# A change to a kernel

A Trainium2 kernel in raw Bass. Each change is traced through the code before it is run; then its result is given, and at the end why.

## The inputs

From the reference program:

~~~python
D_MODEL = 1024
BATCH = 1
SEQ = 1024
DEPTH = 1
DEC_BATCH = 8
DEC_SEQ = 1
PAST_LEN = 1024
PAGE_SIZE = 128
MIX_WIDTH = D_MODEL
FOX_HEADS = 8
FOX_HEAD_DIM = 64
FOX_WIDTH = FOX_HEADS * FOX_HEAD_DIM
GDN_HEADS = 4
GDN_HEAD_DIM = 128
GDN_WIDTH = GDN_HEADS * GDN_HEAD_DIM
GDN_CONV = 4
GDN_CHUNK = 64
FFN_DIM = 2816
FFN_CONV = 3
Q_BLOCK = 128
EPS = 1e-6
NEG_BIG = -1e30
FORGET_BIAS_INIT = 2.0
IN_SECTIONS = (FOX_WIDTH, FOX_WIDTH, FOX_WIDTH, FOX_HEADS,
               GDN_WIDTH, GDN_WIDTH, GDN_WIDTH, GDN_HEADS, GDN_HEADS, GDN_WIDTH)
IN_WIDTH = sum(IN_SECTIONS)
SPLIT_POINTS = tuple(sum(IN_SECTIONS[:i + 1]) for i in range(len(IN_SECTIONS) - 1))
GDN_QKV_SPLIT = (GDN_WIDTH, 2 * GDN_WIDTH)
kernel_name = 'fox_gdn_parallel_heads_convffn_step'
~~~

The reference program's inputs, by name, type and shape:

~~~text
x_prompt: float32 [1, 1024, 1024]
x_sample: float32 [8, 1, 1024]
cache_k: float32 [1, 80, 128, 8, 64]
cache_v: float32 [1, 80, 128, 8, 64]
cache_logf: float32 [1, 80, 128, 8]
state_gdn: float32 [1, 8, 4, 128, 128]
state_gdn_conv: float32 [1, 8, 3, 1536]
state_ffn_conv: float32 [1, 8, 2, 2816]
page_table: int32 [8, 8]
norm_mix: float32 [1, 1024]
w_in: float32 [1, 1024, 3600]
b_forget: float32 [1, 8]
gdn_a_log: float32 [1, 4]
gdn_dt_bias: float32 [1, 4]
w_gdn_conv: float32 [1, 4, 1536]
gdn_out_norm: float32 [1, 128]
w_out: float32 [1, 1024, 1024]
norm_ffn: float32 [1, 1024]
w_up: float32 [1, 1024, 5632]
w_ffn_conv: float32 [1, 3, 2816]
b_ffn_conv: float32 [1, 2816]
w_down: float32 [1, 2816, 1024]
norm_final: float32 [1024]
~~~

## The kernel

This version passes the check below. Parts that the changes do not touch are left out, as marked.

~~~python
from contextlib import ExitStack
import concourse.bass as bass
from concourse import mybir
ALU = mybir.AluOpType
ACT = mybir.ActivationFunctionType
AX = mybir.AxisListType
F32 = mybir.dt.float32
F32R = mybir.dt.float32r
I32 = mybir.dt.int32
RMAX = bass.bass_isa.ReduceOp.max
ds = bass.ds
P = 128
# ... lines 13 to 17 left out
TOK = SEQ + DEC
GRP = TOK // 3
NG = TOK // GRP
FH, FD = 8, 64
FW = FH * FD
GH, GD = 4, 128
GW = GH * GD
PAGES = 8
TAPS = 4
EXT = (TAPS - 1) + SEQ + TAPS * DEC
CONV = EXT - (TAPS - 1)
# ... lines 29 to 34 left out
NEG_BIG = -1e30
# ... lines 36 to 38 left out
STEPS = 4
# ... lines 40 to 45 left out
class OnChip:
    def __init__(self, sem, mixer_sem, sb, ps, x_dram, mix_dram, gate_dram, gdn_dram, a_dram, t_dram, ident, ones,
                 head_ones, head_rows, row_of, later, causal, level_mask, block_mask, norms, gconv, fconv, out_norm, logf_n,
                 beta_n, gcum_n, page_ids, dec_bias, dec_gates):
        self.sem = sem
# ... lines 51 to 56 left out
        self.gdn_dram = gdn_dram
# ... lines 58 to 83 left out
PAIR = 2
# ... lines 85 to 89 left out
class FirstPair:
    def __init__(self, ahead, sem):
# ... lines 92 to 95 left out
        self.qkv = [take(3 * CONV).rearrange("p (y n) -> p y n", y=3) for _ in range(PAIR)]
        self.gc_row = [take(SEQ) for _ in range(PAIR)]
        self.beta_row = [take(SEQ) for _ in range(PAIR)]
        self.z_silu = [take(TOK) for _ in range(PAIR)]
        self.s_dec = [take(SEQ) for _ in range(PAIR)]
        self.rows_loaded, self.k_loaded, self.v_loaded, self.q_loaded, self.s_loaded, self.z_loaded = (
            [sem(f"g_{n}_loaded{h}") for h in range(PAIR)] for n in ("rows", "k", "v", "q", "s", "z"))
# ... lines 103 to 105 left out
def program(nc, t):
# ... lines 107 to 110 left out
    def mixer_sem(name):
        mixer_sems.append(nc.alloc_semaphore(name))
# ... lines 113 to 119 left out
    with stack:
# ... lines 121 to 124 left out
        gdn_dram = nc.dram_tensor("gdn_scratch", [GH, 4, P, CONV], F32, kind="Internal").ap()
# ... lines 126 to 146 left out
        v = OnChip(sem, mixer_sem, sb, ps, x_dram, mix_dram, gate_dram, gdn_dram, a_dram, t_dram, ident, ones, head_ones, head_rows, row_of,
# ... lines 148 to 151 left out
        first = FirstPair(ahead, sem)
        past_loaded = [mixer_sem("past_loaded_sync"), mixer_sem("past_loaded_gpsimd")]
        with ExitStack() as act_scope:
# ... lines 155 to 159 left out
            with ExitStack() as scope:
                tiles = Tiles(t, v, scope)
# ... lines 162 to 179 left out
def norm_and_gates(nc, t, v, past_loaded, tiles, gate_w):
    with ExitStack() as scope:
# ... lines 182 to 230 left out
        def _(sp):
            sp.dma_start(wg_raw[:, :, 0:FH], w_view[:, :, C_FF:C_FF + FH]).then_inc(wg_loaded, 16)
            sp.dma_start(wg_raw[:, :, FH:], w_view[:, :, C_GA:C_GA + 2 * GH]).then_inc(wg_loaded, 16)
# ... lines 234 to 247 left out
            sp.dma_start(bias[R_A:R_A + GH, :], t["gdn_dt_bias"].rearrange("a h -> h a")).then_inc(b_loaded, 16)
            sp.dma_start(coef[R_A:R_A + GH, :], t["gdn_a_log"].rearrange("a h -> h a")).then_inc(b_loaded, 16)
# ... lines 250 to 394 left out
        def _(dve):
            def copy_out(n):
                dve.wait_ge(x_turned, n + 1)
                width = P if n < NBLK else DEC
                for half in range(2):
                    src = ps[:, 2 * (n % 2) + half].rearrange("p (k t) -> p k t", k=4)[:, :, 0:width]
# ... lines 401 to 436 left out
            dve.tensor_copy(v.gconv[:].rearrange("p k n -> p (k n)"), ps[:, 5, 0:28 * 3 * GH])
# ... lines 438 to 441 left out
            for g in range(NG):
                ins = dve.tensor_scalar(y[:, g * GRP:(g + 1) * GRP], ps[0:GROWS, GATE_BANK[g], 0:GRP], bias[:], sign[:], ALU.add, ALU.mult)
# ... lines 444 to 458 left out
            for r, n in ((R_F, FH), (R_A, GH), (R_B, GH)):
# ... lines 460 to 464 left out
                else:
                    at = 64 if r == R_A else 96
                    out = dsel[r:r + n, at:at + 32].rearrange("p (h b) -> p h b", h=GH)
                    a = g_row.unsqueeze(1).broadcast_to([n, GH, DEC])
                    b = v.ident[r:r + n, r:r + n].unsqueeze(2).broadcast_to([n, GH, DEC])
# ... lines 470 to 484 left out
            for half in range(2):
                rows_n = ps[:, 3 + half, 0:4 * GROWS].rearrange("p (c r) -> p c r", c=4)
                dve.tensor_copy(v.logf_n[:, 4 * half:4 * half + 4, :], rows_n[:, :, R_F:R_F + FH])
                dve.tensor_copy(v.beta_n[:, 4 * half:4 * half + 4, :], rows_n[:, :, R_B:R_B + GH])
            dve.tensor_copy(v.gcum_n[:], ps[:, 5, 0:256].rearrange("p (c r) -> p c r", c=NBLK)[:, :, 0:GH])
            dve.tensor_copy(v.logf_n[0:DEC, NBLK, :], ps[0:DEC, 5, 256 + R_F:256 + R_F + FH]).then_inc(gates_out, 1)
        @block.scalar
        def _(act):
# ... lines 493 to 509 left out
            def upper(r, first=0, end=KC):
                cols = RANGES[r][1]
                for k in range(first, end):
                    act.wait_ge(normed, KC * r + k + 1)
                    act.activation(v.hi[:, k, cols], tmp[:, k % TSLOTS, 0:cols.stop - cols.start], ACT.Copy).then_inc(high, 1)
# ... lines 515 to 521 left out
            for a, n, c in GATE_COLS:
                ins = act.activation(wg_hi[:, :, c:c + n], wg_raw[:, :, a:a + n], ACT.Copy)
            ins.then_inc(wg_split, 1)
            for n in range(NBLK + 1):
# ... lines 526 to 529 left out
                if n == 5:
                    tiles.load(act, 0)
# ... lines 532 to 536 left out
            tiles.split(act, 0)
            factor(2)
            save(1)
            tiles.load(act, 1)
            upper(1)
            tiles.evacuate_fox(act, 0, 0)
            tiles.split(act, 1)
# ... lines 544 to 553 left out
            tiles.evacuate_fox(act, 0, 1)
            act.wait_ge(gate_ready, 1)
            act.activation(gate[R_B:R_B + 32, :], gate[R_B:R_B + 32, :], ACT.Exp).then_inc(beta_ready, 1)
            tiles.evacuate_fox(act, 0, 2)
            for q in range(3, 6):
                tiles.evacuate_fox(act, q // NG, q % NG)
            act.wait_ge(dec_copied, 1)
            act.activation(v.dec_gates[:, 0], v.dec_gates[:, 0], ACT.Exp).then_inc(eg_done, 1)
            for q in range(6, EARLY_PIECES):
                tiles.evacuate_fox(act, q // NG, q % NG, refill=q < EARLY_PIECES - 1)
            act.wait_ge(x_saved, 48)
class Count:
    def __init__(self, sem, per=0):
        self.sem, self.per = sem, per
def need(eng, c, j, n):
    value = j * c.per + n
    if value > 0:
        eng.wait_ge(c.sem, value)
FOX_COL = {"v": C_FV, "k": C_FK, "q": C_FQ}
# ... lines 573 to 598 stand in the diff
    for n in range(3):
        for g in range(NG):
            at["w", n, g] = r
            r += 1
    for j in range(STEPS):
        for slot in range(-1, NBLK):
            for part, pos in enumerate("abc"):
                for n, g in pieces.get((j, slot, pos), ()):
                    at["w", n, g] = r
                    r += 1
                if slot in L2_SLOT:
                    at["l2", j, L2_SLOT.index(slot), part] = r
                    r += 1
            if slot == TAIL_SLOT:
# ... lines 613 to 615 left out
PIECES = piece_places()
RING_AT = ring_counts(PIECES)
def ring_bank(r):
    return r % 2 if r < EARLY_PIECES else 5 + r % 2
class Tiles:
    def __init__(self, t, v, scope):
# ... lines 622 to 625 left out
        self.qT, self.kT, self.vT = (v.sb(n, [P, TOK], F32, scope) for n in ("qT", "kT", "vT"))
# ... lines 627 to 630 left out
        self.piece_done = v.mixer_sem("m_piece_done")
        self.piece_out = v.mixer_sem("m_piece_out")
    def load(self, act, n):
        kind, j = kind_of(n)
        col = (FOX_COL.get(kind) or GDN_COL.get(kind) or 0) + j * P
# ... lines 636 to 638 left out
    def split(self, act, n):
# ... lines 640 to 642 left out
        act.activation(self.w_hi[:, n % 2], self.w_raw[:], ACT.Copy).then_inc(self.w_split_hi, 1)
    def split_lo(self, pool, n):
        pool.wait_ge(self.w_split_hi, n + 1)
        pool.tensor_tensor(self.w_lo[:, n % 2], self.w_raw[:], self.w_hi[:, n % 2].bitcast(F32), ALU.subtract).then_inc(self.w_split_lo, 1)
    def project(self, pe, n, g):
# ... lines 648 to 650 left out
        if r >= 2:
            pe.wait_ge(self.piece_out, r - 1)
        for k in range(KC):
            mm = split_piece(pe, v.ps[:, ring_bank(r), 0:GRP], self.w_hi[:, n % 2, k], self.w_lo[:, n % 2, k],
                             v.hi[:, k, g * GRP:(g + 1) * GRP], v.lo[:, k, g * GRP:(g + 1) * GRP],
                             k, k == 0, k == KC - 1)
        mm.then_inc(self.piece_done, 1)
    def refill(self, act, n, g):
        if n + 2 >= NTILES:
# ... lines 660 to 664 left out
    def evacuate_fox(self, act, n, g, refill=True):
        r = RING_AT["w", n, g]
        dst = {"v": self.vT, "k": self.kT, "q": self.qT}[kind_of(n)[0]]
        act.wait_ge(self.piece_done, r + 1)
        act.activation(dst[:, g * GRP:(g + 1) * GRP], self.v.ps[:, ring_bank(r), 0:GRP], ACT.Copy).then_inc(self.piece_out, 1)
# ... lines 670 to 681 left out
PAST = STEPS * DEC
LAST_WEIGHED = 2
def fox(nc, t, v, tiles, front, first):
    with ExitStack() as scope:
# ... lines 686 to 688 left out
        qT, kT, vT = tiles.qT, tiles.kT, tiles.vT
        def blocks(ap):
            return ap.rearrange("p (c i) -> p c i", i=P)
        ext = sb("gdn_ext", [P, 2, EXT])
# ... lines 693 to 697 left out
        ck_row = sb("ck_row", [P, 2, SEQ])
        diag = front[:, SEQ:SEQ + 4 * P].rearrange("p (a h n) -> p a h n", a=2, h=2)
        prob = sb("prob", [P, 2, 2, SEQ])
        probT = sb("probT", [P, 2, NBLK, P])
        v_past = sb("v_past", [P, 2, PAGES, P])
        v_sum = sb("v_sum", [P, DEC, P])
# ... lines 704 to 709 stand in the diff
        rdiag = blocks(sqr[0:2 * NBLK, 0:SEQ])
        small = sb("fox_small", [P, 812])
        off = [0]
        def sm(n):
            off[0] += n
            assert off[0] <= 812
# ... lines 716 to 727 left out
        def count(name, per):
            return Count(v.mixer_sem("m_" + name), per)
        piece_done, piece_out = tiles.piece_done, tiles.piece_out
        nat_turned, nat_out, nat_stored = count("nat_turned", 1), count("nat_out", 2), count("nat_stored", 64)
        dec_cols, self_done, kv_out = count("dec_cols", 1), count("self_done", 1), count("kv_out", 1)
        q_wide_done, q_wide_out = count("q_wide_done", 1), count("q_wide_out", 2)
        ck_loaded, diag_ready = count("ck_loaded", 16), count("diag_ready", NBLK)
        qk_done, scored = count("qk_done", 2 * NROUND), count("scored", 2 * NROUND)
        expd, p_turned = count("expd", 2 * NBLK), count("p_turned", 2 * NBLK)
        p_out_a, p_out_b = count("p_out_a", COPIES), count("p_out_b", COPIES)
        pv_done, pv_out = count("pv_done", NBLK), count("pv_out", NBLK)
        rinv_ready, r_turned, rdiag_ready = count("rinv_ready", 1), count("r_turned", 1), count("rdiag_ready", 1)
        r_wide, normed, mix_stored = count("r_wide", 1), count("normed", 1), count("mix_stored", 16)
        k_loaded = [count(f"kpast_loaded{i}", 0) for i in range(2)]
        v_loaded = [count(f"vpast_loaded{i}", 0) for i in range(2)]
# ... lines 743 to 752 stand in the diff
        def settle(eng, name):
            eng.sem_inc(passed[name], 1)
        NP_ = t["cache_k"].shape[1]
        def evacuated(eng, kind, j):
            eng.wait_ge(piece_out, RING_AT["w", tile_of(kind, j), NG - 1] + 1)
        block = scope.enter_context(nc.Block())
        @block.sync
        def _(sp):
# ... lines 761 to 766 left out
            def load_past(n, dst, cache, pages, loaded):
                j = n // DEC
                for g, page in enumerate(pages):
# ... lines 770 to 781 left out
                need(sp, normed, j, 1)
                settle(sp, "sp")
                sp.dma_start(v.mix_dram[j][:, 0:SEQ], mix_out).then_inc(mix_stored.sem, 16)
            def store_dec(j):
                need(sp, dec_out, j, 1)
                settle(sp, "sp")
# ... lines 788 to 803 stand in the diff
            for n in range(PAST + DEC):
                j, b = divmod(n, DEC)
                if n < PAST:
                    need(sp, k_used, 0, n - 1)
                    held[n] = pages_of(n)
                    load_k(n, held[n])
                if b == 0 and 0 < j < STEPS:
                    load_ck(j)
                if b == 2 and 0 < j < STEPS:
                    store_mix(j - 1)
                if b == 6 and 0 < j < STEPS:
# ... lines 815 to 820 left out
            sp.wait_ge(mix_stored.sem, 16 * STEPS)
            sp.wait_ge(dec_stored.sem, 16 * STEPS)
        @block.tensor
        def _(pe):
            def project(j, slot, pos):
                for n, g in PIECES.get((j, slot, pos), ()):
                    tiles.project(pe, n, g)
            def l2_sums(j, slot, part):
                if slot not in L2_SLOT:
                    return
                y = L2_SLOT.index(slot)
                r, w = RING_AT["l2", j, y, part], CONV // NG
                need(pe, sq_ready, j, y + 1)
                pe.wait_ge(piece_out, r - 1)
                pe.matmul(ps[:, ring_bank(r), 0:w], v.ones[:], sqr[:, part * w:(part + 1) * w], start=True, stop=True).then_inc(piece_done, 1)
            def turn_tail(j):
                r = RING_AT["tail", j]
                need(pe, conv_done, j, 3)
                pe.wait_ge(piece_out, r - 1)
                for y in range(3):
                    mm = pe.transpose(ps[0:TAPS - 1 + DEC, ring_bank(r), y * P:(y + 1) * P], tail[:, y], v.ident[:])
# ... lines 842 to 884 left out
            def turn_v(j):
                evacuated(pe, "v", j)
                need(pe, scored, j, 0)
                for c in range(NBLK):
                    pe.transpose(ps[:, c // 4, (c % 4) * P:(c % 4 + 1) * P], vT[:, c * P:(c + 1) * P], v.ident[:])
            def turn_k(j):
# ... lines 891 to 893 left out
                mm.then_inc(nat_turned.sem, 1)
            def prologue(j):
                if j < STEPS:
# ... lines 897 to 899 left out
                if j < STEPS:
# ... lines 901 to 905 left out
                if j < STEPS:
# ... lines 907 to 913 left out
                    need(pe, dec_cols, j, 1)
# ... lines 915 to 917 left out
                    pe.transpose(ps[0:DEC, 7, P:2 * P], vT[:, SEQ:TOK], v.ident[:])
# ... lines 919 to 922 left out
                if j:
                    need(pe, rdiag_ready, j - 1, 1)
                    if j < STEPS:
                        need(pe, kv_out, j, 1)
                    need(pe, pv_out, j - 1, NBLK)
                    for half, bank in enumerate((7, 4)):
                        mm = pe.matmul(ps[:, bank, 0:512], v.head_rows[:], rdiag[:, 4 * half:4 * half + 4].rearrange("u c q -> u (c q)"), start=True, stop=True)
                    mm.then_inc(r_wide.sem, 1)
            def slot(j, i):
# ... lines 932 to 949 left out
            for j in range(STEPS + 1):
                prologue(j)
                for i in range(NBLK):
                    if j < STEPS:
                        slot(j, i)
# ... lines 955 to 957 left out
        def _(act):
            def evacuate_gdn(n, g):
                kind, j = kind_of(n)
                r = RING_AT["w", n, g]
                y = GDN_KINDS.index(kind)
                act.wait_ge(piece_done, r + 1)
                if g == 0:
# ... lines 965 to 977 stand in the diff
                    if n_ < GRP:
                        new = e[:, TAPS - 1 + SEQ:].rearrange("p (b i) -> p b i", b=DEC)[:, :, TAPS - 1]
                        ins = act.activation(new, src[:, n_:GRP], ACT.Copy)
                    ins.then_inc(piece_out, 1)
                tiles.refill(act, n, g)
            def pieces_out(j, slot, pos):
                for n, g in PIECES.get((j, slot, pos), ()):
                    if kind_of(n)[0] in FOX_COL:
                        if g == 0:
                            need(act, nat_turned, j, 1)
                            need(act, dec_cols, j, 1)
                            need(act, self_done, j, 1)
                        tiles.evacuate_fox(act, n, g)
                    else:
                        evacuate_gdn(n, g)
            def rstd_out(j, slot, part):
                if slot not in L2_SLOT:
                    return
                y = L2_SLOT.index(slot)
                r, w = RING_AT["l2", j, y, part], CONV // NG
                act.wait_ge(piece_done, r + 1)
                act.activation(sqr[:, part * w:(part + 1) * w], ps[:, ring_bank(r), 0:w], ACT.Copy).then_inc(piece_out, 1)
# ... lines 1000 to 1004 left out
            def store_tail(j):
# ... lines 1006 to 1008 left out
                act.activation(tail_rows[:].rearrange("p y n -> p (y n)"), ps[0:TAPS - 1 + DEC, ring_bank(r), 0:3 * P], ACT.Copy).then_inc(piece_out, 1)
                tp = t["new_gdn_conv_prompt"][0, 0].rearrange("i (y n) -> i y n", y=3)
                ts = t["new_gdn_conv_sample"][0, :, TAPS - 2, :].rearrange("b (y n) -> b y n", y=3)
                act.wait_ge(piece_out, r + 1)
# ... lines 1013 to 1021 left out
            def probs_out(j, i, h):
                n = min(4, i + 1)
                need(act, p_turned, j, 2 * i + h + 1)
                act.activation(probT[:, h, 0:n], ps[:, 2, 0:n * P].rearrange("p (c i) -> p c i", c=n), ACT.Copy).then_inc(p_out_a.sem, 1)
            def values_out(j, i):
# ... lines 1027 to 1029 left out
                act.activation(mix[:, i * P:(i + 1) * P], ps[:, 4, 0:P], ACT.Copy).then_inc(pv_out.sem, 1)
            def tap0(j, y):
                need(act, ctx_in, j, y + 1)
                if y == 0:
                    need(act, nat_stored, j, 64)
                    need(act, y_stored[0], j, 0)
                if y == 1:
                    need(act, y_stored[1], j, 0)
                if y == 2:
                    need(act, y_stored[2], j, 0)
                    need(act, mix_stored, j, 0)
                act.activation(conv[:, y], ext[:, y % 2, 0:CONV], ACT.Copy, scale=conv_j[:, y, 0:1]).then_inc(tap_done.sem, 1)
# ... lines 1042 to 1045 left out
                act.activation(sqr[:], conv[:, y], ACT.Square).then_inc(sq_ready.sem, 1)
            def store_mix(j):
                need(act, normed, j, 1)
                act.dma_start(v.mix_dram[j][:, 0:SEQ], mix_out).then_inc(mix_stored.sem, 16)
            def store_dec(j):
                need(act, dec_out, j, 1)
# ... lines 1052 to 1057 stand in the diff
                act.activation(score[:, b], score[:, b], ACT.Exp).then_inc(dexp.sem, 1)
            def exp_factors(j):
                need(act, fsub_ready, j, 1)
                act.activation(factors, factors, ACT.Exp).then_inc(factors_ready.sem, 1)
            def prologue(j):
                if j:
                    values_out(j - 1, NBLK - 1)
                if j < STEPS:
                    need(act, nat_turned, j, 1)
                    act.activation(v_nat[:, 0:4], ps[:, 0].rearrange("p (c i) -> p c i", c=4), ACT.Copy)
                    need(act, y_stored[0], j, 0)
                    act.activation(k_nat[:, 0:4], ps[:, 2].rearrange("p (c i) -> p c i", c=4), ACT.Copy).then_inc(nat_out.sem, 1)
                    pieces_out(j, -1, "a")
                    need(act, q_wide_done, j, 1)
                    act.activation(q_wide[:, 0:4], ps[:, 2].rearrange("p (c i) -> p c i", c=4), ACT.Copy).then_inc(q_wide_out.sem, 1)
# ... lines 1073 to 1083 left out
                if j:
                    need(act, l2_out, j - 1, 2)
                    store(j - 1, 1, conv[:, 1])
            def slot(j, i):
# ... lines 1088 to 1105 left out
                if i == 3:
                    tap0(j, 2)
                    for y in range(2):
                        need(act, conv_done, j, y + 1)
                        act.activation(conv[:, y], conv[:, y], ACT.Silu)
                    act.drain()
                    square(j, 0)
                rstd_out(j, i, 2)
                if i == TAIL_SLOT:
                    store_tail(j)
# ... lines 1116 to 1133 stand in the diff
                        exp_decode(NBLK * j + i)
                    if j == STEPS and i == 1:
                        store_mix(j - 1)
                    if j and i == 1:
                        exp_factors(j - 1)
            store_dec(STEPS - 1)
            for c in (*y_stored, nat_stored, tail_stored):
                need(act, c, STEPS, 0)
        @block.gpsimd
        def _(pool):
            for s in range(2):
                ins = pool.memset(ext[:, s, 0:TAPS - 1], 0.0)
            ins.then_inc(ext_zeroed, 1)
            tiles.split_lo(pool, 4)
            def make_diag(j, i):
# ... lines 1149 to 1151 left out
                if before >= 0:
                    bj, bi = divmod(before, NBLK)
# ... lines 1154 to 1157 left out
                need(pool, dexp, 0, n + 1)
                need(pool, v_loaded[n % 2], 0, 128 * (n // 2 + 1))
                vb = v_past[:, n % 2].rearrange("p g (h d) -> p (g h) d", h=2)
                probs = score[:, n % DEC].rearrange("p g h -> p (g h)")
                pool.tensor_tensor(vb, vb, probs.unsqueeze(2).broadcast_to([P, 2 * PAGES, FD]), ALU.mult).then_inc(v_weighed.sem, 1)
            def all_max(j):
# ... lines 1164 to 1170 stand in the diff
                    make_diag(j, 1)
                for i in range(NBLK):
                    n = NBLK * j + i
                    if j and i == 0:
# ... lines 1175 to 1182 stand in the diff
        def _(dve):
            def score_round(j, i, p):
                r = ROUND_AT[i, p]
                rest = 512 if p < rounds_of(i) - 1 else i * P
                a = 512 * p
                for h in range(2):
# ... lines 1189 to 1192 left out
                    first = -NEG_BIG if p == 0 else part0[:, u:u + 1]
# ... lines 1194 to 1196 left out
                    if rest > a:
                        part = (part0, part1)[p][:, u:u + 1]
                        ins = dve.tensor_tensor_reduce(out=prob[:, i % 2, h, a:rest], in0=ps[:, h, 0:rest - a], in1=ck_row[:, h, a:rest],
                                                       scale=-SCALE, scalar=first, op0=ALU.add, op1=ALU.min, accum_out=part)
                        first = part
                    if p == rounds_of(i) - 1:
# ... lines 1203 to 1207 left out
                        ins = dve.tensor_tensor_reduce(out=prob[:, i % 2, h, i * P:(i + 1) * P], in0=ps[:, h, i * P - a:(i + 1) * P - a],
                                                       in1=diag[:, i % 2, h], scale=-SCALE, scalar=first, op0=ALU.add, op1=ALU.min,
# ... lines 1210 to 1279 left out
            def context(j, y):
                e = ext[:, y % 2]
                decode = e[:, TAPS - 1 + SEQ:].rearrange("p (b i) -> p b i", b=DEC)
                evacuated(dve, GDN_KINDS[y], j)
                dve.tensor_copy(decode[:, :, 0:3], conv_j[:, y, 4:28].rearrange("p (b i) -> p b i", b=DEC)).then_inc(ctx_in.sem, 1)
                if y == 0 and j:
                    dve.wait_ge(piece_out, RING_AT["tail", j - 1] + 1)
                dve.tensor_copy(tail[:, y, 0:3], e[:, SEQ:SEQ + 3])
                dve.tensor_copy(tail[:, y, 3:3 + DEC], decode[:, :, TAPS - 1])
            def taps(j, y):
                need(dve, tap_done, j, y + 1)
                for i in range(1, TAPS):
                    if i > 1:
                        dve.drain()
                    ins = dve.scalar_tensor_tensor(out=conv[:, y], in0=ext[:, y % 2, i:i + CONV], scalar=conv_j[:, y, i:i + 1], in1=conv[:, y],
                                                   op0=ALU.mult, op1=ALU.add)
                ins.then_inc(conv_done.sem, 1)
# ... lines 1297 to 1299 left out
            def prologue(j):
# ... lines 1301 to 1303 left out
                if j < STEPS:
                    if j:
                        need(dve, conv_done, j, 0)
# ... lines 1307 to 1311 left out
                    dve.tensor_copy(v_dec[:, j % 2], vT[:, SEQ:TOK])
                    dve.tensor_tensor(qk_self, qT[:, SEQ:TOK], kT[:, SEQ:TOK], ALU.mult).then_inc(dec_cols.sem, 1)
                    need(dve, nat_turned, j, 1)
                    dve.tensor_copy(v_nat[:, 4:8], ps[:, 1].rearrange("p (c i) -> p c i", c=4))
                    need(dve, y_stored[0], j, 0)
# ... lines 1317 to 1376 left out
def gdn(nc, t, v, first, space):
    with ExitStack() as scope:
# ... lines 1379 to 1387 left out
        qkv = first.qkv + [sb(f"g_qkv{h}", [P, 3, CONV])[:] for h in second_pair]
        z_silu = first.z_silu + [sb(f"g_z{h}", [P, TOK])[:] for h in second_pair]
# ... lines 1390 to 1430 left out
        def count(name, per):
            return [Count(v.mixer_sem(f"g_{name}{s}"), per) for s in range(PAIR)]
# ... lines 1433 to 1435 left out
        q_loaded, s_loaded, z_loaded = loads("q_loaded", first.q_loaded), loads("s_loaded", first.s_loaded), loads("z_loaded", first.z_loaded)
# ... lines 1437 to 1442 left out
        a_stored, a_loaded = Count(v.mixer_sem("g_a_stored"), 16 * PAIR), Count(v.mixer_sem("g_a_loaded"), 16 * NB)
        solved, t_stored, t_loaded = Count(v.mixer_sem("g_solved"), 1), Count(v.mixer_sem("g_t_stored"), 16), Count(v.mixer_sem("g_t_loaded"), 16 * NB)
        z_done, z_out, xy_done, xy_out = count("z_done", 6), count("z_out", 6), count("xy_done", 6), count("xy_out", 6)
# ... lines 1446 to 1476 left out
        def _(sp):
            def load_first(s, h):
                sp.dma_start(gc_row[h], v.gate_dram[R_A + h:R_A + h + 1, :].broadcast_to([P, SEQ])).then_inc(rows_loaded[h].sem, 16)
                sp.dma_start(beta_row[h], v.gate_dram[R_B + h:R_B + h + 1, :].broadcast_to([P, SEQ])).then_inc(rows_loaded[h].sem, 16)
                sp.dma_start(qkv[h][:, 1], v.gdn_dram[h, 1]).then_inc(k_loaded[h].sem, 16)
            def load_rest(s, h):
                sp.dma_start(qkv[h][:, 2], v.gdn_dram[h, 2]).then_inc(v_loaded[h].sem, 16)
                sp.dma_start(qkv[h][:, 0], v.gdn_dram[h, 0]).then_inc(q_loaded[h].sem, 16)
                sp.dma_start(blocks(s_dec[h]), t["state_gdn"][0, :, h:h + 1].rearrange("b a k e -> k (b a) e")).then_inc(s_loaded[h].sem, 16)
                sp.dma_start(z_silu[h], v.gdn_dram[h, 3][:, 0:TOK]).then_inc(z_loaded[h].sem, 16)
# ... lines 1487 to 1518 left out
            for pair in range(PAIRS):
# ... lines 1520 to 1525 left out
                if pair == 0:
                    for s, h in heads(0):
                        need(sp, o_ready[s], 0, 1)
                        sp.dma_start(v.mix_dram[GH + h], oT[s]).then_inc(mix_stored[s].sem, 16)
# ... lines 1530 to 1533 left out
        def _(pe):
# ... lines 1535 to 1542 left out
            def turn_v(pair, s, h, bank):
                need(pe, v_loaded[h], 0, 16)
                turn(bank, blocks(qkv[h][:, 2, 0:SEQ])).then_inc(v_turned[s].sem, 1)
            def turn_k(pair, s, h, bank):
                need(pe, k_loaded[h], 0, 16)
                turn(bank, blocks(qkv[h][:, 1, 0:SEQ])).then_inc(k_turned[s].sem, 1)
            def keys_keys(pair, s, h, bank):
                need(pe, k_scaled_ready[s], pair, 1)
                per_chunk(bank, blocks(qkv[h][:, 1, 0:SEQ]), blocks(k_scaled[h])).then_inc(kk_done[s].sem, 1)
            def keys_queries(pair, s, h, bank):
                need(pe, q_loaded[h], 0, 16)
                per_chunk(bank, blocks(qkv[h][:, 1, 0:SEQ]), blocks(qkv[h][:, 0, 0:SEQ])).then_inc(qk_done[s].sem, 1)
            def products_32(pair):
                for s, h in heads(pair):
                    need(pe, t_out[s], pair, 2)
                    for c in range(NBLK):
                        for p in range(2):
# ... lines 1560 to 1562 left out
                            if c == NBLK - 1:
                                mm.then_inc(z_done[s].sem, 1)
# ... lines 1565 to 1575 left out
            def products_64(pair):
                even, odd = level_blocks(6, 0)
                for s, h in heads(pair):
                    need(pe, xy_out[s], pair, 4)
                    for hf in range(2):
# ... lines 1581 to 1583 left out
                        mm.then_inc(z_done[s].sem, 1)
# ... lines 1585 to 1591 left out
            def products_16(pair):
                for s, h in heads(pair):
                    need(pe, level_ready[s], pair, 1)
                    need(pe, x0_ready[s], pair, 1)
                    for hf in range(2):
                        for c in range(4 * hf, 4 * hf + 4):
                            mm = pe.matmul(ps[:, 4 * s + hf, (c % 4) * P:(c % 4 + 1) * P], masked_a[pair][s][:, c], inv[s][:, c], start=True, stop=True)
                        mm.then_inc(z_done[s].sem, 1)
# ... lines 1600 to 1718 left out
        def _(act):
# ... lines 1720 to 1755 left out
            def product_out_32(pair, s, p):
# ... lines 1757 to 1759 left out
                act.activation(z_mat[pair][s][odd, :, even], ps[odd, 4 * s + p, 0:256].rearrange("p (c i) -> p c i", c=NBLK), ACT.Copy).then_inc(z_out[s].sem, 1)
            def product_out_64(pair, s, hf):
# ... lines 1762 to 1764 left out
                act.activation(z_mat[pair][s][odd, 4 * hf:4 * hf + 4, even], ps[odd, 4 * s + hf, 0:256].rearrange("p (c i) -> p c i", c=4), ACT.Copy).then_inc(z_out[s].sem, 1)
# ... lines 1766 to 1772 left out
            for pair in range(PAIRS):
# ... lines 1774 to 1792 left out
                for c in range(NBLK):
                    for s, h in heads(pair):
                        need(act, vn_done[s], pair, c + 1)
                        need(act, oc_done[s], pair, c)
                        act.activation(v_new[s][:], ps[:, 3 * s, 0:GD], ACT.Copy).then_inc(vn_out[s].sem, 1)
                    for s, h in heads(pair):
                        need(act, oc_done[s], pair, c + 1)
                        act.activation(oT[s][:, c * P:(c + 1) * P], ps[:, 3 * s + 2, 0:P], ACT.Copy).then_inc(oc_out[s].sem, 1)
# ... lines 1801 to 1806 left out
                if pair == PAIRS - 1:
                    for i in range(2):
                        act.wait_ge(space.wo_loaded[i], 16)
                        act.activation(space.w_hi[:, i], space.w_raw[:, i], ACT.Copy).then_inc(space.wo_hi, 1)
# ... lines 1811 to 1816 left out
        def _(pool):
# ... lines 1818 to 1831 left out
            for s, h in heads(1):
                need(pool, k_loaded[h], 0, 16)
                need(pool, rows_loaded[h], 0, 32)
                pool.tensor_tensor(k_scaled[h], qkv[h][:, 1, 0:SEQ], beta_row[h], ALU.mult).then_inc(k_scaled_ready[s].sem, 1)
# ... lines 1836 to 1848 left out
        def _(dve):
# ... lines 1850 to 1887 left out
            def decay_queries(pair, s, h):
                need(dve, eg_row_ready[s], pair, 1)
                need(dve, qk_done[s], pair, 1)
                dve.tensor_tensor(qkv[h][:, 0, 0:SEQ], qkv[h][:, 0, 0:SEQ], eg_row[h], ALU.mult).then_inc(q_ready[s].sem, 1)
# ... lines 1892 to 1955 left out
            for s, h in heads(0):
                need(dve, k_loaded[h], 0, 16)
                dve.tensor_tensor(k_scaled[h], qkv[h][:, 1, 0:SEQ], beta_row[h], ALU.mult).then_inc(k_scaled_ready[s].sem, 1)
# ... lines 1959 to 2048 left out
def feed_forward(nc, t, v, space):
    with ExitStack() as scope:
# ... lines 2051 to 2074 left out
        conv_done, silu_done, gate_zeroed = v.sem("gate_conv_done"), v.sem("gate_silu_done"), v.sem("gate_zeroed")
        tail_ready, tail_turned, tail_out, tail_stored = v.sem("gt_ready"), v.sem("gt_turned"), v.sem("gt_out"), v.sem("gt_stored")
        ctx_copied = v.sem("gate_ctx_copied")
        KEPT, SLOTS, PASSES, COLS = 4, 4, KC // 2, 2
        UNITS, ROT = FT // 2, FT // 2 - 2
        PIECES = COLS * NG
# ... lines 2081 to 2087 left out
        y_sums, y_rstd_ready, y_turned, y_stored = v.sem("y_sums"), v.sem("y_rstd"), v.sem("y_turned"), v.sem("y_stored")
# ... lines 2089 to 2108 left out
        def _(sp):
# ... lines 2110 to 2151 left out
            for n in range(NBLK + 1):
                sp.wait_ge(y_out[n % 2], n // 2 + 1)
                if n < NBLK:
                    sp.dma_start(t["y_prompt"][0, n * P:(n + 1) * P], act_t[:, 8 + n, 0:D]).then_inc(y_stored, 16)
                else:
                    sp.dma_start(t["y_sample"].rearrange("b a d -> (b a) d"), act_t[0:DEC, 8 + n, 0:D]).then_inc(y_stored, 16)
            sp.wait_ge(ctx_copied, 16)
            sp.wait_ge(y_stored, 16 * (NBLK + 1))
# ... lines 2160 to 2185 left out
        def _(pe):
# ... lines 2187 to 2218 left out
            for g in range(NG):
                if g == 2:
                    pe.wait_ge(sums_out, 1)
                pe.matmul(ps[:, 6 + g % 2, 0:GRP], v.ones[:], total[:, group(g)], start=True, stop=True).then_inc(sums_done, 1)
# ... lines 2223 to 2240 left out
            def down_piece(c, u, j, k):
                n, m, g = UNITS * c + u, j // NG, j % NG
                kk, slot = 2 * u + k, act_slot(c, 2 * u + k)
# ... lines 2244 to 2302 left out
            pe.wait_ge(down_totalled, PIECES * PASSES)
# ... lines 2304 to 2312 left out
        def _(act):
            act.sem_inc(tail_stored, 32)
            def split_out(n):
# ... lines 2316 to 2318 left out
                act.activation(w_hi[:, n % 2], w_raw[:, n % 2], ACT.Copy).then_inc(wo_hi, 1)
            def split_up(f, i):
# ... lines 2321 to 2325 left out
                act.activation(w_hi[:, i], w_raw[:, i], ACT.Copy).then_inc(wu_hi, 1)
            for k in ORDER:
                if k < 6:
                    act.wait_ge(mix_loaded[k], 16)
                act.activation(mix_hi[:, k], mix_tile(k), ACT.Copy).then_inc(mix_hi_ready, 1)
            act.wait_ge(mix_lo_ready, KC)
            for n in range(KC):
                for g in range(NG):
                    act.wait_ge(x_added, NG * n + g + 1)
                    act.activation(v.hi[:, n, group(g)], xT[:, n, group(g)], ACT.Copy, scale=v.norms[:, n, 1:2]).then_inc(x_hi, 1)
# ... lines 2336 to 2343 left out
            for g in range(NG):
                act.wait_ge(sums_done, g + 1)
                act.activation(rstd[:, group(g)], ps[:, 6 + g % 2, 0:GRP], ACT.Ln, scale=1.0 / D, bias=EPS).then_inc(sums_out, 1)
            act.drain()
            act.activation(rstd, rstd, ACT.Exp, scale=-0.5).then_inc(rstd_ready, 1)
            def channel_tile(f):
                act.wait_ge(conv_done, f + 1)
                act.activation(y, y, ACT.Silu).then_inc(silu_done, 1)
# ... lines 2352 to 2358 left out
            def high_down(n):
                act.wait_ge(wd_loaded[n % SLOTS], 16 * (n // SLOTS) + 16)
                if n >= SLOTS:
                    c, u = (n - SLOTS) // UNITS, (n - SLOTS) % UNITS
                    act.wait_ge(down_done if u == UNITS - 1 else wd_used, PIECES * (c + 1) if u == UNITS - 1 else (UNITS - 1) * c + u + 1)
                act.activation(unit_slot(w_hi, n), unit_slot(w_raw, n), ACT.Copy).then_inc(wd_hi, 1)
            def kept(g):
                act.wait_ge(piece_done, 2 * NG * FT - NG + g + 1)
                for k in range(KEPT):
                    act.activation(v.hi[:, k, group(g)], act_t[:, k, group(g)], ACT.Copy).then_inc(kept_hi, 1)
            def high_unit(c, u):
                r = rotated(c, u)
                if r >= 2:
                    b, w = (r - 2) // ROT, (r - 2) % ROT + 2
                    act.wait_ge(down_done if w == UNITS - 1 else wd_used, PIECES * (b + 1) if w == UNITS - 1 else (UNITS - 1) * b + w + 1)
                slot = act_slot(c, 2 * u)
                act.activation(v.hi[:, slot:slot + 2], act_t[:, 2 * u:2 * u + 2], ACT.Copy).then_inc(rot_hi, 1)
            def scaled(c):
                for j in range(PIECES):
# ... lines 2378 to 2382 left out
                    act.activation(x2(k)[:, cols], x2(k)[:, cols], ACT.Copy, scale=v.norms[:, k, 2:3]).then_inc(x_scaled, 1)
# ... lines 2384 to 2420 left out
        def _(dve):
# ... lines 2422 to 2429 left out
            def add(n, g):
                dve.wait_ge(out_done, NG * n + g + 1)
                x = xT[:, n, group(g)]
                dve.tensor_tensor(x, x, ps[:, NG * (n % 2) + g, 0:GRP], ALU.add).then_inc(x_added, 1)
# ... lines 2434 to 2447 left out
            def gated_tile(f):
# ... lines 2449 to 2466 left out
                ins.then_inc(conv_done, 1)
# ... lines 2468 to 2487 left out
            def low_unit(c, u):
                dve.wait_ge(rot_hi, rotated(c, u) + 1)
                slot = act_slot(c, 2 * u)
                dve.tensor_tensor(v.lo[:, slot:slot + 2], act_t[:, 2 * u:2 * u + 2], v.hi[:, slot:slot + 2].bitcast(F32), ALU.subtract).then_inc(rot_lo, 1)
# ... lines 2492 to 2497 left out
            for c in range(PASSES):
# ... lines 2499 to 2504 left out
                for j in range(PIECES):
                    q, x = PIECES * c + j, x2(COLS * c + j // NG)[:, group(j % NG)]
                    dve.wait_ge(down_done, q + 1)
                    dve.tensor_tensor(x, x, ps[:, bank(c, j), 0:GRP], ALU.add).then_inc(down_added, 1)
# ... lines 2509 to 2543 left out
~~~

## The check

Each version is built for the chip and then run in the instruction-level simulator with its race detector on. The run must end, and the outputs must be finite and agree with the reference within bounds. A version can fail by a data race, a semaphore race, a deadlock, NaN or inf, wrong values, a read of memory that it has not written, or a refusal by the build. The simulator fills memory that was never written with NaN and refuses most reads of bytes that still belong to an earlier tile. The race detector takes semaphore waits and drains, with what follows from them, as order. Queue order serves between TensorE's matmuls and transposes, except in the row-tile case below; on another engine it does not order a compute instruction's write after an earlier compute instruction's read, whatever the distance. It also counts as data races, when nothing orders them, two engines on one PSUM bank and 32-partition quadrant, reads included; two matmuls from different row tiles of one tiling mode into one bank and quadrant; and two Pool instructions in which different Q7 cores both read or both write the same 16 partitions, the cores being counted from each operand's start partition. A wait on an engine's compute instruction covers its earlier compute instructions. Most reads of SBUF or PSUM bytes last written under another tensor's name are refused, padding included.

## Change 1, to the kernel above

~~~diff
--- before.py
+++ after.py
@@ -573,26 +573,28 @@
 GDN_COL = {"gq": C_GQ, "gk": C_GK, "gv": C_GV, "gz": C_GZ}
 FOX_KINDS, GDN_KINDS = ("v", "k", "q"), ("gq", "gk", "gv", "gz")
 NTILES = 28
+FIRST_Z = NTILES - GH
 def tile_of(kind, j):
     if kind in FOX_COL:
-        return FOX_KINDS.index(kind) if j == 0 else 7 * j + FOX_KINDS.index(kind)
-    return 3 + 7 * j + GDN_KINDS.index(kind)
+        return 6 * j + FOX_KINDS.index(kind)
+    return FIRST_Z + j if kind == "gz" else 3 + 6 * j + GDN_KINDS.index(kind)
 def kind_of(n):
     if n < 3:
         return FOX_KINDS[n], 0
-    j, i = divmod(n - 3, 7)
-    return (GDN_KINDS[i], j) if i < 4 else (FOX_KINDS[i - 4], j + 1)
-PIECE_PLACE = ((-1, "a"), (-1, "b"), (0, "a"), (0, "b"), (1, "a"), (1, "b"), (2, "a"), (2, "b"), (3, "a"), (3, "b"),
-               (4, "a"), (4, "b"), (5, "a"), (5, "b"), (5, "c"), (6, "a"), (6, "b"), (6, "c"), (7, "a"), (7, "b"), (7, "c"))
+    if n >= FIRST_Z:
+        return "gz", n - FIRST_Z
+    j, i = divmod(n - 3, 6)
+    return (GDN_KINDS[i], j) if i < 3 else (FOX_KINDS[i - 3], j + 1)
+GDN_PLACES = ((-1, "a"), (-1, "b"), (0, "a"), (0, "b"), (1, "a"), (1, "b"), (2, "a"), (2, "b"), (3, "a"))
+FOX_PLACES = ((4, "a"), (4, "b"), (5, "a"), (6, "a"), (6, "b"), (6, "c"), (7, "a"), (7, "b"), (7, "c"))
+Z_PLACES = ((3, "b"), (4, "a"), (4, "b"), (5, "a"), (5, "b"), (5, "c"), (6, "a"), (6, "b"), (6, "c"), (7, "a"), (7, "b"), (7, "c"))
 EARLY_PIECES = 9
 L2_SLOT, TAIL_SLOT = (4, 6), 5
 def piece_places():
     pieces = {}
     for j in range(STEPS):
-        for k, (slot, pos) in enumerate(PIECE_PLACE):
-            n = 3 + 7 * j + k // NG
-            if n < NTILES:
-                pieces.setdefault((j, slot, pos), []).append((n, k % NG))
+        for k, (slot, pos) in enumerate(GDN_PLACES + (FOX_PLACES if j < STEPS - 1 else Z_PLACES)):
+            pieces.setdefault((j, slot, pos), []).append((3 + 6 * j + k // NG, k % NG))
     return pieces
 def ring_counts(pieces):
     at, r = {}, 0
@@ -704,6 +706,7 @@
         k_past = sb("k_past", [P, 2, PAGES, P])
         mix = sb("mix", [P, SEQ])
         mix_out = conv[:, 2, 0:SEQ]
+        z_rows = [vT[:], ext[:, 1, TAPS - 1:TAPS - 1 + TOK], ext[:, 0, TAPS - 1:TAPS - 1 + TOK], vT[:]]
         kv_dec = sb("kv_dec", [DEC, 2, P])
         tail = sb("conv_tail", [P, 3, TAPS - 1 + DEC])
         tail_rows = sb("conv_tail_rows", [TAPS - 1 + DEC, 3, P])
@@ -743,10 +746,11 @@
         k_used, dsub_ready, dexp, v_weighed, v_summed = (count(n, DEC) for n in ("kpast_used", "dsub_ready", "dexp", "v_weighed", "v_summed"))
         dmax_all, fsub_ready, factors_ready, den_ready, dval_done = (count(n, 1) for n in ("dmax_all", "fsub_ready", "factors_ready", "den_ready", "dval_done"))
         dec_out, dec_stored = count("dec_out", 1), count("dec_stored", 16)
-        ctx_in, tap_done, conv_done, conv_silu = count("ctx_in", 3), count("tap_done", 3), count("conv_done", 3), count("conv_silu", 2)
+        ctx_in, tap_done, conv_done, conv_silu = count("ctx_in", 3), count("tap_done", 3), count("conv_done", 3), count("conv_silu", 1)
         sq_ready, rs_ready, l2_out = count("sq_ready", 2), count("rs_ready", 2), count("l2_out", 2)
         tail_out, tail_stored = count("tail_out", 1), count("tail_stored", 32)
         y_stored = [count(f"gdn_stored{y}", 16) for y in range(4)]
+        z_done = count("z_silu", 1)
         ext_zeroed = v.mixer_sem("m_ext_zeroed")
         ctx_copied = v.mixer_sem("m_ctx_copied")
         passed = {e: v.mixer_sem("m_passed_" + e) for e in ("dve", "pool", "sp")}
@@ -788,16 +792,19 @@
                 sp.dma_start(v.mix_dram[j][:, SEQ:TOK], dec_mix[:, j % 2]).then_inc(dec_stored.sem, 16)
             def load_first_pair():
                 sp.wait_ge(piece_done, RING_AT["w", NTILES - 1, NG - 1] + 1)
-                for c in y_stored:
+                for c in y_stored[0:3]:
                     need(sp, c, PAIR, 0)
                 for h in range(PAIR):
                     sp.dma_start(first.gc_row[h], v.gate_dram[R_A + h:R_A + h + 1, :].broadcast_to([P, SEQ])).then_inc(first.rows_loaded[h], 16)
                     sp.dma_start(first.beta_row[h], v.gate_dram[R_B + h:R_B + h + 1, :].broadcast_to([P, SEQ])).then_inc(first.rows_loaded[h], 16)
                     sp.dma_start(first.qkv[h][:, 1], v.gdn_dram[h, 1]).then_inc(first.k_loaded[h], 16)
+                for h in range(PAIR):
                     sp.dma_start(first.qkv[h][:, 2], v.gdn_dram[h, 2]).then_inc(first.v_loaded[h], 16)
+                    sp.dma_start(first.qkv[h][:, 0], v.gdn_dram[h, 0]).then_inc(first.q_loaded[h], 16)
                 for h in range(PAIR):
-                    sp.dma_start(first.qkv[h][:, 0], v.gdn_dram[h, 0]).then_inc(first.q_loaded[h], 16)
                     sp.dma_start(blocks(first.s_dec[h]), t["state_gdn"][0, :, h:h + 1].rearrange("b a k e -> k (b a) e")).then_inc(first.s_loaded[h], 16)
+                need(sp, y_stored[3], STEPS, 0)
+                for h in range(PAIR):
                     sp.dma_start(first.z_silu[h], v.gdn_dram[h, 3][:, 0:TOK]).then_inc(first.z_loaded[h], 16)
             load_ck(0)
             held = {}
@@ -965,13 +972,19 @@
                     if y == 0:
                         act.wait_ge(ext_zeroed, 1)
                         need(act, conv_done, j, 0)
-                    if y == 1:
-                        need(act, y_stored[3], j, 0)
-                    if y >= 2:
-                        need(act, conv_done, j, y - 1)
+                    if y == 2:
+                        need(act, conv_done, j, 1)
+                    if y == 3 and j in (1, 2):
+                        need(act, conv_done, STEPS - 1, j + 1)
+                    if y == 3 and j == 0:
+                        need(act, nat_turned, STEPS - 1, 1)
+                        need(act, dec_cols, STEPS - 1, 1)
+                        need(act, self_done, STEPS - 1, 1)
+                    if y == 3 and j == 3:
+                        need(act, y_stored[3], 1, 0)
                 src, a, e = ps[:, ring_bank(r), 0:GRP], g * GRP, ext[:, y % 2]
                 if y == 3:
-                    act.activation(e[:, TAPS - 1 + a:TAPS - 1 + a + GRP], src, ACT.Copy).then_inc(piece_out, 1)
+                    act.activation(z_rows[j][:, a:a + GRP], src, ACT.Copy).then_inc(piece_out, 1)
                 else:
                     n_ = min(GRP, SEQ - a)
                     ins = act.activation(e[:, TAPS - 1 + a:TAPS - 1 + a + n_], src[:, 0:n_], ACT.Copy)
@@ -1052,6 +1065,11 @@
                 act.dma_start(v.mix_dram[j][:, SEQ:TOK], dec_mix[:, j % 2]).then_inc(dec_stored.sem, 16)
             def store(j, y, src):
                 act.dma_start(v.gdn_dram[j, y][:, 0:src.shape[-1]], src).then_inc(y_stored[y].sem, 16)
+            def silu_z(h):
+                act.activation(z_rows[h], z_rows[h], ACT.Silu).then_inc(z_done.sem, 1)
+            def store_z(h):
+                need(act, z_done, h, 1)
+                store(h, 3, z_rows[h])
             def exp_decode(n):
                 j, b = divmod(n, DEC)
                 need(act, dsub_ready, 0, n + 1)
@@ -1116,18 +1134,24 @@
                 if i == 5:
                     need(act, conv_done, j, 3)
                     act.activation(conv[:, 2], conv[:, 2], ACT.Silu).then_inc(conv_silu.sem, 1)
-                    z = ext[:, 1, TAPS - 1:TAPS - 1 + TOK]
-                    act.activation(z, z, ACT.Silu).then_inc(conv_silu.sem, 1)
+                    if j == STEPS - 1:
+                        silu_z(0)
                     square(j, 1)
-                    need(act, conv_silu, j, 2)
+                    need(act, conv_silu, j, 1)
                     store(j, 2, conv[:, 2])
-                    store(j, 3, z)
+                    if j == STEPS - 1:
+                        store_z(0)
                 if i == 6:
                     need(act, l2_out, j, 1)
                     store(j, 0, conv[:, 0])
             tiles.split(act, 4)
             for j in range(STEPS + 1):
                 prologue(j)
+                if j == STEPS:
+                    for h in range(1, GH):
+                        silu_z(h)
+                    for h in range(1, GH):
+                        store_z(h)
                 for i in range(NBLK):
                     if j < STEPS:
                         slot(j, i)
@@ -1164,7 +1188,6 @@
                 need(pool, dsub_ready, j, DEC)
                 settle(pool, "pool")
                 pool.partition_all_reduce(d_all.rearrange("p b h -> p (b h)"), lane_max[:, j % 2].rearrange("p b h -> p (b h)"), P, RMAX).then_inc(dmax_all.sem, 1)
-            SPLIT_AT = {0: 5, 1: 6, 3: 7, 4: 8, 5: 9, 6: 10, 7: 11}
             for j in range(STEPS + 1):
                 if j < STEPS:
                     make_diag(j, 0)
@@ -1175,8 +1198,10 @@
                         all_max(j - 1)
                     if j < STEPS and i + 2 < NBLK:
                         make_diag(j, i + 2)
-                    if j < STEPS and i in SPLIT_AT and SPLIT_AT[i] + 7 * j < NTILES:
-                        tiles.split_lo(pool, SPLIT_AT[i] + 7 * j)
+                    for pos in "abc":
+                        for tile, g in PIECES.get((j, i, pos), ()):
+                            if g == NG - 1 and tile + 2 < NTILES:
+                                tiles.split_lo(pool, tile + 2)
                     if 0 <= n - 1 < PAST - LAST_WEIGHED:
                         weigh(n - 1)
         @block.vector
~~~

### Trace

1. The diff, hunk by hunk.
- Tile order: `FIRST_Z = 24`. The gz tiles become 24 to 27; `tile_of`, `kind_of`, the place tables and `piece_places` are rewritten.
- `z_rows`: vT, ext 1, ext 0, vT for heads 0 to 3.
- `conv_silu` counts 1 per j; `z_done` is new.
- `load_first_pair`: three `y_stored` waits for 32, then `y_stored[3]` at 64 before the z loads.
- `evacuate_gdn`: new waits for y = 1, 2, 3; z goes to `z_rows[j]`.
- `silu_z` and `store_z` are new.
- Slot 5 handles z head 0 at j = 3; heads 1 to 3 follow `prologue(4)`.
- Pool: `SPLIT_AT` is replaced by a walk over `PIECES`.

2. Numbering. `tile_of("v",1)` = 6, and `kind_of(6)` gives divmod(3,6) = (0,3), so ("v",1). `tile_of("q",3)` = 20, and divmod(17,6) = (2,5) gives ("q",3). gv of j = 3 is 3+18+2 = 23, then gz is 24 to 27. Places: j < 3 has 18, tiles 3+6j to 8+6j; j = 3 has 21, tiles 21 to 27. Every tile from 3 to 27 appears once, in ring order, and the order inverts exactly.

3. Pool splits. Tile 3 ends at (0,a), so slot 0 splits 5. Tile 4 ends at slot 1 (6), tile 5 at 3 (7), tile 6 at 5 (8), tile 7 at 6 (9), tile 8 at 7 (10). At j = 1, tile 9 ends at slot 0 and splits 11. At j = 3, tiles 21, 22, 23, 24, 25 split 23, 24, 25, 26, 27; tiles 26 and 27 stop at `tile + 2 < NTILES`. With `split_lo(pool, 4)` ahead of the loop, each of 5 to 27 is split once in increasing order, as `pool.wait_ge(self.w_split_hi, n + 1)` requires. The body of `refill` is left out.

4. Ring. In `ring_counts` each position puts w before l2, so j = 3, slot 4 is z0 piece 1, l2 a, z0 piece 2, l2 b, l2 c. Slot 5 is three z1 pieces, then the tail. Slot 7 is three z3 pieces, and nothing follows them. Does an empty position such as (5,"b") at j < 3 upset anything? `PIECES.get(..., ())` yields nothing on PE and ACT alike, so the counts agree.

5. Fox v pieces move to slots 4a, 4b, 5a. Is vT still being read? `evacuate_fox` is preceded at g = 0 by `nat_turned`, `dec_cols` and `self_done` for that j. `turn_v` and the v_dec copy precede those signals. The earlier slot changes no condition; this closes.

6. ext reuse. gk into ext 1 no longer waits. Its last readers are `context`, tap 0 and `taps` for (j-1, 1). ACT waited earlier for `conv_done` at 3j for gq, and DVE signals those in order, each covering its tap 0 through `tap_done`. This closes. z1 into ext 1 waits `need(act, conv_done, 3, 2)` = 11, past gk. z2 into ext 0 waits for 12, past gv. Both close.

7. vT as a z buffer. z0 waits for `nat_turned`, `dec_cols` and `self_done` at 4, the last fox head's counts. z3 waits `need(act, y_stored[3], 1, 0)` = 16. Only `store_z(0)` has been issued by then, since the other z stores come after `prologue(4)`. The 16 therefore means that store landed, and no other increment can meet it.

8. z stores and the first pair. `z_done` is 1 after `silu_z(0)`; `store_z(1)`, `(2)`, `(3)` wait for 2, 3, 4, so each DMA follows its own Silu. `y_stored[3]` totals 64, which SP awaits before either z load and ACT awaits at its end. For y = 0 to 2 the wait is 32; tap 0 at j gates on `y_stored` at 16j, so 32 cannot come from mixed stores. Could SP's wait for 64 cut off loads that ACT needs to reach `prologue(4)`? The call site of `load_first_pair` is left out. The new signal comes right after `prologue(4)`, so no cycle shows.

9. In-place Silu against the evacuations. Both run on ACT. The Trainium skill's PSUM page says the ScalarE queue is strict FIFO, but its Vector page reports a ScalarE accumulator output read stale by the next op without a semaphore. Queue order is thus not visibility, and the kernel itself puts `act.drain()` between Silu and `square`. What orders each z evacuation before its Silu? The ring can: PE waits `piece_out` at r-1 before piece r, so ACT's wait for `piece_done` of piece r covers evacuation r-2.
- z0: last piece r, then l2 b = r+1 and l2 c = r+2. `rstd_out(3, 4, 2)` waits for r+2, which covers r. Closed before slot 5.
- z1: pieces 5a to 5c, then the tail and slot 6 pieces. Closed.
- z2: 6c = r, l2 c = r+1, 7a = r+2. Closed.
- z3: 7a = r, 7b = r+1, 7c = r+2. Evacuating 7c waits for `piece_done` r+3, so PE saw `piece_out` r+1; only 7a is covered. 7b and 7c have no successor in the ring.

10. Does another wait cover 7b and 7c before `silu_z(3)`? `silu_z` holds no wait and no drain, and neither do `silu_z(1)` and `silu_z(2)` ahead of it. `refill` returns at `n + 2 >= NTILES`. In `prologue(4)` the printed waits are `values_out(3, 7)`, on PE's value product, and `need(act, l2_out, 3, 2)`.
- l2_out descends from slot 6 sums, ACT work older than slot 7.
- The value product depends on `probs_out(3, 7, h)`. If the second `probs_out` were issued after 7c, its `p_out_a` would return through PE and cover 7c. If 7c follows it, nothing does.

The ACT slot body with that order is left out. PE's own wait on piece 7c reaches no further than 7a. PE's `evacuated` waits belong to j < 4, and load_first_pair's wait on `piece_done` is on SP.

11. Consequence. `silu_z(3)` reads and rewrites all of vT, the last third written by 7c's activation. The printed lines carry no `piece_out` wait there, whereas `store_tail` does have `act.wait_ge(piece_out, r + 1)` before its read. `store_z(3)` waits only for the Silu. The access pair is same-engine, read after write and write after write, without a printed semaphore or drain.

12. Weighing. Numbering, splits, the ring, ext reuse, counts and DRAM order close. The one open place is the Silu on z3 over vT after pieces 7b and 7c: the ring covers every z evacuation but these two, and only the unseen order within the ACT slot could cover them. If it does not, the detector would report it. A data race is forecast, with real doubt because those slot lines are left out.

Verdict before the run: it fails with a data race (chance of passing: 45 in 100).

### Result

The version failed with a data race.

~~~text
RaceCondition: Single-core race (core 0)
READ(vT) without proper synchronization with prior op WRITE(vT) which is Activation instruction #514, but this READ is only synchronized with Activation instructions through #513.
Prior Instruction I-9680 : ACT Activation wait:S[m_piece_done]>=112 out=[dt.float32@vT_set+688:[[1032, 128], [1, 344]]] in=[dt.float32@ps_set+3072:[[4096, 128], [1, 344]], 0, 1, 0] func=ActivationFunctionType.Copy  update:S[m_piece_out]++1
Current Instruction I-9689 : ACT Activation out=[dt.float32@vT_set:[[1032, 128], [1, 1032]]] in=[dt.float32@vT_set:[[1032, 128], [1, 1032]], 0, 1, 0] func=ActivationFunctionType.Silu  update:S[m_z_silu]++1
~~~

## Trying a fix

Steps 9 to 11 found this fault. Instruction #514, with `m_piece_done` >= 112 and offset 688, is piece 7c (r = 111); the Silu I-9689 is `silu_z(3)`. Synchronization reaches #513 only. Waiting in `silu_z` for the tile's last `piece_out` guards every head.

~~~diff
--- before.py
+++ after.py
@@ -1067,4 +1067,5 @@
                 act.dma_start(v.gdn_dram[j, y][:, 0:src.shape[-1]], src).then_inc(y_stored[y].sem, 16)
             def silu_z(h):
+                evacuated(act, "gz", h)
                 act.activation(z_rows[h], z_rows[h], ACT.Silu).then_inc(z_done.sem, 1)
             def store_z(h):
~~~

For head 3, `evacuated` waits for `piece_out` at 112, which only the 7c evacuation completes, so all three writes of vT precede the Silu. Each head's evacuations are issued by ACT before its Silu, so the wait adds no cycle. Later increments of `piece_out` follow the counted ones on ACT. No count or space changes. What remains is a second fault behind this race, in the z stores, the first-pair loads or left-out users of the changed counts. Chance of passing: 85 in 100.

The patched version passed the check.

The pass confirms that waiting for `piece_out` cures the fault: `silu_z(3)` now follows the last evacuation into vT, though the patched version was not run on a chip. For heads 0 to 2 the wait asks for what the ring already proved, so it adds no order there. No other printed place needs the same mend.

## Why change 1 failed

By the check, semaphore waits and drains give order, and ACT's queue does not order a read after a write. Before the change, z sat at (3,"b"), (4,"a") and (4,"b"), its Silu came at slot 5, and the l2 sum of (4,"c") proved its last evacuation. Harm on a chip is unclear: `silu_z(1)` and `silu_z(2)` run between, and the Trainium skill's Vector page reports stale same-engine reads between consecutive instructions, which one intervening instruction removed on the Vector engine.

The trace in hindsight. Steps 9 to 11 decided it. Step 9 says "7b and 7c have no successor in the ring"; 7b has one, 7c, but that successor does not prove 7b evacuated, so the conclusion stood for the ring alone. Step 10 left the cover open, because it rested on the left-out order in the ACT slot. The message settles it: 7c alone is uncovered, and 7b, issued earlier, is covered by an unprinted path. Step 1 lists new waits in `evacuate_gdn` for y = 1, 2, 3, but the diff drops the wait of y = 1, leaves that of y = 2 as it was and puts new waits only on y = 3; step 6 has it right that gk no longer waits. The trace named no second fault, and the pass of the patched version bears out, in the simulator, its closings on tile numbering, splits and store counts.

To carry over. When an instruction that uses evacuated data moves to follow the last pieces of a two-bank ring, check which later ring step, wait or drain proves each evacuation finished, since the ring proves a piece's evacuation only through the piece two places later, and the last two have none.
